# A change to a kernel

A Trainium2 kernel in raw Bass. Each change is traced through the code before it is run; then its result is given, and at the end why.

## The inputs

From the reference program:

~~~python
D_MODEL = 1024
BATCH = 1
SEQ = 512
DEPTH = 2
DEC_BATCH = 8
DEC_SEQ = 16
PAST_LEN = 256
CHUNK = 64
N_EVEN = (DEPTH + 1) // 2
N_ODD = DEPTH // 2
RMS_EPS = 1e-6
LN_EPS = 1e-5
CONF_DIM = 512
CONF_WIDTH = 31
SSD_HEADS = 8
SSD_HEAD_DIM = 64
SSD_DIM = SSD_HEADS * SSD_HEAD_DIM
SSD_STATE = 128
SSD_GROUPS = 2
SSD_CONV = 4
SSD_XBC = SSD_DIM + 2 * SSD_GROUPS * SSD_STATE
SSD_CHUNK = CHUNK
EV_PROJ = 2 * CONF_DIM + SSD_DIM + SSD_XBC + SSD_HEADS
EV_MIX = CONF_DIM + SSD_DIM
SC_DIM = 512
SC_WIDTH = 3
FOX_HEADS = 8
FOX_HEAD_DIM = 64
FOX_DIM = FOX_HEADS * FOX_HEAD_DIM
Q_BLOCK = 128
OD_PROJ = 3 * SC_DIM + 3 * FOX_DIM + FOX_HEADS
OD_MIX = SC_DIM + FOX_DIM
MEM_TOKENS = 256
MEM_HEADS = 4
MEM_HEAD_DIM = 128
MEM_DIM = MEM_HEADS * MEM_HEAD_DIM
FFN_DIM = -(-8 * D_MODEL // (3 * 256)) * 256
kernel_name = 'hybrid_stream_encoder_step'
~~~

The reference program's inputs, by name, type and shape:

~~~text
x_prompt: float32 [1, 512, 1024]
x_sample: float32 [8, 16, 1024]
state_conf_conv: float32 [1, 8, 30, 512]
state_ssd_conv: float32 [1, 8, 3, 1024]
state_ssd: float32 [1, 8, 8, 64, 128]
state_sconv: float32 [1, 8, 2, 512]
cache_fox_k: float32 [1, 8, 256, 8, 64]
cache_fox_v: float32 [1, 8, 256, 8, 64]
cache_fox_logf: float32 [1, 8, 256, 8]
cache_mem_k: float32 [2, 8, 256, 4, 128]
cache_mem_v: float32 [2, 8, 256, 4, 128]
mem_prompt: float32 [1, 256, 1024]
norm_mix_g: float32 [2, 1024]
norm_cross_g: float32 [2, 1024]
norm_mem_g: float32 [2, 1024]
norm_ffn_g: float32 [2, 1024]
ev_w_in: float32 [1, 1024, 2568]
ev_w_out: float32 [1, 1024, 1024]
conf_dw_w: float32 [1, 31, 512]
conf_dw_b: float32 [1, 512]
conf_ln_g: float32 [1, 512]
conf_ln_b: float32 [1, 512]
ssd_conv_w: float32 [1, 4, 1024]
ssd_conv_b: float32 [1, 1024]
ssd_dt_bias: float32 [1, 8]
ssd_a_log: float32 [1, 8]
ssd_d: float32 [1, 8]
ssd_norm_g: float32 [1, 512]
od_w_in: float32 [1, 1024, 3080]
od_w_out: float32 [1, 1024, 1024]
sconv_w: float32 [1, 3, 512]
fox_q_norm_g: float32 [1, 64]
fox_k_norm_g: float32 [1, 64]
fox_f_bias: float32 [1, 8]
xa_wq: float32 [2, 1024, 512]
xa_wk: float32 [2, 1024, 512]
xa_wv: float32 [2, 1024, 512]
xa_wo: float32 [2, 512, 1024]
xa_q_norm_g: float32 [2, 128]
xa_k_norm_g: float32 [2, 128]
ffn_w1: float32 [2, 1024, 2816]
ffn_w3: float32 [2, 1024, 2816]
ffn_w2: float32 [2, 2816, 1024]
~~~

## The kernel

This version passes the check below. Parts that the changes do not touch are left out, as marked.

~~~python
from contextlib import ExitStack
import numpy as np
import concourse.bass as bass
from concourse import mybir
F32 = mybir.dt.float32
F32R = mybir.dt.float32r
BF16 = mybir.dt.bfloat16
ALU = mybir.AluOpType
ACT = mybir.ActivationFunctionType
AX_X = mybir.AxisListType.X
P = 128
D = 1024
KD = D // P
SEQ, REQ, STEP = 512, 8, 16
NS = REQ * STEP
T = SEQ + NS
# ... lines 17 to 19 left out
PASSES = (4, 5, 5, 4, 4)
PLAIN = PASSES[0]
GK = max(PASSES)
CONF, CW = 512, 31
XBC, XW = 1024, 4
SC, SW = 512, 3
NH = 8
HD = 64
MH, MT = 4, 256
CPROMPT, CREQ = CW - 1 + SEQ, CW - 1 + STEP
CONF_ROW = CPROMPT + REQ * CREQ
XPROMPT, XREQ = XW - 1 + SEQ, XW - 1 + STEP
XBC_ROW = XPROMPT + REQ * XREQ
# ... lines 33 to 38 left out
RING = 4
WCH = 2048
# ... lines 41 to 50 left out
PAR = {}
# ... lines 52 to 65 left out
TILE0 = {k: v[0] for k, v in TILE.items() if k != "_"}
APPLIED, NORM, _a, _m = {}, [], 0, 0
# ... lines 68 to 74 left out
    APPLIED[_n] = _a
# ... lines 76 to 86 left out
        elif _n not in ADDS:
# ... lines 88 to 93 left out
CHUNKS, CHUNK, PIECE0 = [], {}, {"_": 0}
def _chunks(name, count, width, ends):
    CHUNK[name] = len(CHUNKS)
# ... lines 97 to 112 left out
USE = {_u: _i for _i, _u in enumerate(USES)}
# ... lines 114 to 146 left out
def xbc_tile(j):
    return TILE0["xbc"] + j
def fv_tile(c):
    return TILE0["fva"] + c if c < NCH - 1 else TILE0["fvb"]
def z_tile(j):
    return TILE0["z" + "ab"[j // 2]] + j % 2
FQK = [0, 4, 1, 5, 2, 6, 3, 7]
FOX = [("prompt", j, qt) for j in range(NH // 2) for qt in reversed(range(4))]
# ... lines 155 to 164 left out
NX = 10
# ... lines 166 to 169 left out
def build(nc, dram):
    ctx = ExitStack()
    with ctx:
        def sb(name, shape):
            return ctx.enter_context(nc.sbuf_tensor(name, shape, F32))
        def sem(name):
            return ctx.enter_context(nc.semaphore(name))
        const = sb("const", [P, CONST["_"]])
        par = sb("par", [P, PAR["_"]])
        def cst(name, rows=P):
            o, n = CONST[name]
            return const[0:rows, o:o + n]
        def cstb(name, rows=P):
            return cst(name, rows).bitcast(BF16)
# ... lines 184 to 189 stand in the diff
        ring = sb("ring", [P, RING, WCH])
        work = sb("work", [P, 4, T])
        sq = work[:, 0:2, :]
        with nc.sbuf_tensor("rstd_split", [P, 2, T], F32R) as rstd_r:
            pass
        rstd = sb("rstd", [P, 2, T])
        tmp = work[:, 2:4, :]
# ... lines 197 to 208 left out
        ARENA = 24064
        with nc.sbuf_tensor("front", [P, KD * T + ARENA], F32) as front:
# ... lines 211 to 223 left out
        def overlay(name, at, *shape):
            with ExitStack() as over:
                if at:
                    over.enter_context(nc.sbuf_tensor(name + "_room", [P, at], F32))
                return over.enter_context(nc.sbuf_tensor(name, [P, *shape], F32R))
# ... lines 229 to 231 left out
        od_rows_r = overlay("od_rows", ODD, 8 * T)
        od_w = overlay("od_weights", OD_W, 2, KD, P)
        fox_hi = overlay("fox_high", FQK_AT, 4, T)
        fox_low = overlay("fox_low", FV_AT + NCH * 512, 2, T)
        fv_hi = overlay("fv_high", FV_HI, KD, 512)
        ev_lo = overlay("ev_low", 0, KD, T)
# ... lines 238 to 243 stand in the diff
        with nc.sbuf_tensor("front_r", [P, KD * T + ARENA], F32R) as front_r:
            def split_rows(at, *shape):
                n = int(np.prod(shape))
                return front_r[:, KD * T + at:KD * T + at + n].rearrange("p (s k t) -> p s k t", s=shape[0], k=shape[1])
        hs = ctx.enter_context(nc.sbuf_tensor("h_split", [P, 2, KD, T], F32R))
        ctx.enter_context(nc.sbuf_tensor("rows_room", [P, GS_AT - 2 * KD * T], F32R))
        gs = ctx.enter_context(nc.sbuf_tensor("g_split", [P, 2, GK, T], F32R))
        ws = ctx.enter_context(nc.sbuf_tensor("w_split", [P, 2, 2, KD * P], F32R))
# ... lines 252 to 266 left out
        aglu = r(4, CONF_ROW)
        xbcp = r(KD, XBC_ROW)
        scan_room = r.at
        zs = r(4, T)
        memx = arena[:, scan_room:scan_room + KD * MT].rearrange("p (k m) -> p k m", k=KD)
        acc = r(4, T)
# ... lines 273 to 357 left out
        def fv_piece(i):
            half = slice(4 * (i % 2), 4 * (i % 2) + 4)
            src = ring[:, (CHUNK["fv"] + i // 2) % RING, :].rearrange("p (k n) -> p k n", k=KD)[:, half]
            return src, fv_hi[:, half, i // 2 * 256:(i // 2 + 1) * 256], fv_low(i // 2)[:, half]
        def evout_piece(i):
            at = (CHUNK["evout"] + i // 2) % RING
# ... lines 364 to 369 stand in the diff
                       for w in (ring, ring_r))
            return src, od_w[:, i % 2], lo
        gate = [work[:, 2, :], work[:, 3, :]]
# ... lines 373 to 375 left out
        FLOG_ROWS = 64 + 32 + NH
# ... lines 377 to 385 left out
        G = [ctx.enter_context(nc.psum_tensor(f"G{i}", [P, 1024], F32)) for i in range(2)]
# ... lines 387 to 389 left out
        HT = T // 2
        GF = [G[i][:, 512 - HT:512 + HT] for i in range(2)]
# ... lines 392 to 408 left out
        od_rows_hi, od_rows, od_high, od_split = map(sem, ("od_rows_hi", "od_rows", "od_high", "od_split"))
        op_high, op_low, sum_ready, up_done = map(sem, ("op_high", "op_low", "sum_ready", "up_done"))
        row_norm, row_sum, row_diff, row_high, row_low = map(
            sem, ("row_norm", "row_sum", "row_diff", "row_high", "row_low"))
        a_read, b_read, copied, c11_read, c12_read, c22_ready, g_left = map(
# ... lines 414 to 419 stand in the diff
        wo_high, wo_split = sem("wo_high"), sem("wo_split")
        rtok_done, fv_high_done, fv_split, wf_ready = map(sem, ("rtok_done", "fv_high_done", "fv_split", "wf_ready"))
        h_hi, q_eps, silu = map(sem, ("h_hi", "q_eps", "silu"))
        ones_in, const_in, par_in, mem_in, pads_in = map(
            sem, ("ones_in", "const_in", "par_in", "mem_in", "pads_in"))
        x_in = [sem(f"x_in{i}") for i in range(KD // 2)]
        chunk_in = [sem(f"chunk_in{i}") for i in range(RING)]
        tile_done = sem("tile_done")
        read = [sem(f"read{i}") for i in range(2)]
# ... lines 429 to 433 left out
        added = sem("added")
        stat_read, rstd_ready = sem("stat_read"), sem("rstd_ready")
# ... lines 436 to 442 stand in the diff
        scan_x, scan_b, scan_l, scan_e, scan_y, scan_s, scan_run = map(
            sem, ("scan_x", "scan_b", "scan_l", "scan_e", "scan_y", "scan_s", "scan_run"))
        btok_ready, lm_ready, ee_ready, run_off = map(sem, ("btok_ready", "lm_ready", "ee_ready", "run_off"))
        xdt_ready, xdte_ready, pm_ready, y_read, state_ready = map(
            sem, ("xdt_ready", "xdte_ready", "pm_ready", "y_read", "state_ready"))
        skip_ready, crun_ready, run_decayed, run_state, run_added = map(
# ... lines 449 to 451 left out
        fox_done, fox_neg, fox_exp, fox_norm = map(sem, ("fox_done", "fox_neg", "fox_exp", "fox_norm"))
        turn_done, turn_read, value_done, value_read = map(
            sem, ("turn_done", "turn_read", "value_done", "value_read"))
        neg_ready, prob_ready, qblk_ready = map(sem, ("neg_ready", "prob_ready", "qblk_ready"))
# ... lines 456 to 458 left out
        sc_out = sem("sc_out")
        y_out, last_done, last_read = map(sem, ("y_out", "last_done", "last_read"))
# ... lines 461 to 469 stand in the diff
            eng.wait_ge(read[n % 2], n // 2 + 1)
        def padded(buf, j, pad, prompt, req, off):
            a = buf[:, j, off:off + SEQ]
            b = buf[:, j, prompt:prompt + REQ * req].rearrange("p (r t) -> p r t", r=REQ)
            return a, b[:, :, off:off + STEP]
        def piece(name, u, s):
# ... lines 476 to 481 left out
            parts = [split_weights(name, s, part).rearrange("p (k n) -> p k n", k=KD) for part in range(2)]
# ... lines 483 to 508 left out
        def up_operand(l, f, i):
            if f < PLAIN:
                w = ring[:, CHUNK[f"up{l}", f] % RING, :].rearrange("p (k n) -> p k n", k=KD)
                hi, lo = (ws[:, i, part, :].rearrange("p (k n) -> p k n", k=KD) for part in range(2))
# ... lines 513 to 544 left out
        def runs(ap):
            return ap.rearrange("p (r t) -> p r t", r=REQ)
        @block.sync
        def _(sp):
# ... lines 549 to 551 left out
            def load(c, idx, free):
                array, _, width, _ = CHUNKS[c]
# ... lines 554 to 567 left out
            sp.dma_start(const[:, EARLY:], dram["const"][:, EARLY:]).then_inc(const_in, 16)
            def short_conv_states():
                sp.wait_ge(sc_in, 16 * 4)
                for j in range(4):
                    read_wait(sp, TILE0["cgu"] + 2 * j + 1)
                    sp.dma_start(dram["o_sc_p"][:, j], cgu[:, j, SEQ:SEQ + SW - 1]).then_inc(sc_out, 16)
                    sp.dma_start(dram["o_sc_s"][:, j], cgu[:, j, SPROMPT:].rearrange(
                        "p (r t) -> p r t", r=REQ)[:, :, STEP:]).then_inc(sc_out, 16)
            for c in range(2, len(CHUNKS)):
                if c == CHUNK["fqk"]:
# ... lines 578 to 583 stand in the diff
                    sp.dma_start(dram["o_y"][:, j, 0:HT], x[:, j, 0:HT]).then_inc(y_out, 16)
                sp.wait_ge(down_read, LAYERS * DOWNS - KD + j + 1)
                at = HT if j == KD - 1 else 0
                sp.dma_start(dram["o_y"][:, j, at:T], x[:, j, at:T]).then_inc(y_out, 16)
            sp.wait_ge(y_out, 16 * (KD + 1))
        @block.gpsimd
        def _(pool):
            stores = [0]
            def store(dst, src, early=False):
                pool.dma_start(dst, src).then_inc(early_outs if early else outs, 16)
                stores[0] += not early
# ... lines 595 to 597 left out
            for j in range(4):
                pool.dma_start(aglu[:, j, CPROMPT:].rearrange("p (r t) -> p r t", r=REQ)[:, :, 0:CW - 1],
                               dram["conf_state"][:, j]).then_inc(pads_in, 16)
            for j in range(KD):
                pool.dma_start(xbcp[:, j, XPROMPT:].rearrange("p (r t) -> p r t", r=REQ)[:, :, 0:XW - 1],
                               dram["xbc_state"][:, j]).then_inc(pads_in, 16)
            def memory_keys(l):
                for i in range(l * MH, (l + 1) * MH):
                    key = mkT[:, l, i % MH, :]
                    pool.wait_ge(rstd_ready, i + (3 if l else 2))
                    nc.gpsimd.tensor_tensor(key, key, rstd[:, (i + (0 if l else 1)) % 2, 0:MT], ALU.mult).then_inc(pool_self, 1)
# ... lines 609 to 632 stand in the diff
            read_wait(pool, TILE0["mv1"])
            read_wait(pool, TILE0["mv1"] + 1)
            store(dram["o_mv"], mv[:, :, :, :])
            pool.wait_ge(state_ready, NCH - 1)
            store(dram["o_ssd_p"], hT)
            for i in range(2, 8):
                pool.wait_ge(ev_high, i - 1)
                src, hi, lo = evout_piece(i)
                nc.gpsimd.tensor_tensor(lo, src, hi.bitcast(F32), ALU.subtract).then_inc(ev_split, 1)
# ... lines 642 to 653 left out
            def output_low(l, i):
                pool.wait_ge(wo_high, 4 * l + i + 1)
                src, hi, lo = wo_chunk(l, i)
# ... lines 657 to 681 left out
            def low_part(q):
                pool.wait_ge(high, PIECE0["cgu"] + q + 1)
                name, u, s = PIECES1[q]
                src, hi, lo = piece(name, u, s)
# ... lines 686 to 743 left out
        def _(pe):
            nsq, nready, nstat = [0], [0], [0]
            nS, nQ = [0, 0], [0, 0]
            def mm(out, lhsT, rhs, start, stop, **kw):
                return nc.tensor.matmul(out, lhsT, rhs, start=start, stop=stop, **kw)
            def chunk(c):
                pe.wait_ge(chunk_in[c % RING], 16 * (c // RING + 1))
                return c % RING
            def begin(n, before=None):
                pe.wait_ge(read[n % 2], n // 2 if before is None else before)
                return G[n % 2]
            def project(n, wslot, col, KT, rhs, cols=256, width=T, normed=None, halfway=None, scaled=None):
                out = begin(n)
                wide = min(512, width)
                for k in range(KT):
                    if normed is not None:
                        pe.wait_ge(applied, normed + k)
                    if scaled is not None:
                        pe.wait_ge(scaled, k + 1)
                    w = ring[:, wslot, k * cols + col:k * cols + col + P]
                    first, last = k == 0, k == KT - 1
                    m = mm(out[:, 0:wide], w, rhs(k)[:, 0:wide], first, last)
                    if width > 512:
                        m = mm(out[:, 512:width], w, rhs(k)[:, 512:width], first, last)
                    if halfway is not None and k == KT // 2 - 1:
                        m.then_inc(halfway, 1)
                m.then_inc(tile_done, 1)
            def split_product(n, slot, p, KT, rhs, weights="up", before=None, normed=None, start=0, stop=True):
# ... lines 772 to 775 left out
                for k in range(KT):
                    if normed is not None:
                        pe.wait_ge(applied, normed + k)
                    for wpart, xpart in ((0, 0), (0, 1), (1, 0)):
                        w = split_weights(weights, slot, wpart)[:, k * P:(k + 1) * P]
                        for f in range(2):
                            fr = slice(f * HT, (f + 1) * HT)
# ... lines 783 to 786 left out
            def rows(buf):
                return lambda k: buf[:, k, :]
# ... lines 789 to 811 left out
            def projections(name, tiles, KT, rhs, cols=256, after=None, norm=None):
                normed = APPLIED[norm] - KD + 1 if norm else None
                for n in range(tiles):
                    if n % 2 == 0:
                        s = chunk(CHUNK[name] + n // 2)
                    project(TILE0[name] + n, s, n % 2 * P, KT, rhs, cols=cols, normed=None if n else normed)
                    if after:
                        after(n)
            def residual_stat(name, width=T):
                pe.wait_ge(added, ADDED0[name] + KD - 2)
# ... lines 822 to 835 stand in the diff
                read_wait(pe, n_parts)
                pe.wait_ge(const_in, 16)
                mm(out[0:NH, 0:512], cst("d8"), parts[:, 0:512], True, True)
                mm(out[0:NH, 512:T], cst("d8"), parts[:, 512:T], True, True).then_inc(tile_done, 1)
            def frame_major(n, lhs, sa, sc, beside):
# ... lines 841 to 853 left out
            def memory_keys(l):
                for n in range(4):
                    if n % 2 == 0:
                        s = chunk(CHUNK[f"mk{l}"] + n // 2)
                    project(TILE0[f"mk{l}"] + n, s, n % 2 * P, KD, lambda k: memh[:, l, k, :], width=MT,
                            normed=1 if l and n == 0 else None, scaled=mem_scaled if l == 0 and n == 0 else None)
                    if l == 0 and n == 1:
                        total = rstd[:, nstat[0] % 2, :]
                        last = sq[:, 1, :]
# ... lines 863 to 866 left out
                        for m2 in range(2):
                            fr = slice(m2 * P, (m2 + 1) * P)
# ... lines 869 to 878 left out
            def memory_values(l):
                sa, sc = chunk(CHUNK[f"mv{l}"]), chunk(CHUNK[f"mv{l}"] + 1)
                beside = [{}, {}] if l else [{2: lambda: key_stat(0, 2), 5: lambda: key_stat(0, 3)},
                                             {5: lambda: residual_stat("x")}]
                for m2 in range(2):
                    frame_major(TILE0[f"mv{l}"] + m2, lambda k: memh[:, l, k, m2 * P:(m2 + 1) * P], sa, sc, beside[m2])
            def conv_stat(adds):
                pe.wait_ge(conv_added, adds)
# ... lines 887 to 901 stand in the diff
            out = begin(n)
            pe.wait_ge(const_in, 16)
            pe.wait_ge(de_ready, 1)
            for v in range(2):
                for c in range(NCH):
                    at = (v * NCH + c) * NH
# ... lines 908 to 916 stand in the diff
                fr = slice(c * P, (c + 1) * P)
                pe.wait_ge(btok_ready, c)
                for j in range(4):
                    m = nc.tensor.transpose(scan_X[:, j * P:(j + 1) * P], xbcc[:, j, fr], ident)
# ... lines 921 to 945 left out
            def scan_outputs(c):
                fr, b = slice(c * P, (c + 1) * P), c % 2
# ... lines 948 to 1441 left out
        def _(act):
            nsq, nsum, nstat, nself = [0], [0], [0], [0]
            def A(*a, **k):
                return nc.scalar.activation(*a, **k)
# ... lines 1446 to 1473 left out
            def evacuate(dst, n, func=ACT.Copy, width=T, out=G):
                tile_wait(act, n)
                A(dst, out[n % 2][:, 0:width], func).then_inc(read[n % 2], 1)
# ... lines 1477 to 1494 left out
            def high_part(name, u, s, done, count, i=0):
# ... lines 1496 to 1499 left out
                src, hi, _ = piece(name, u, s)
# ... lines 1501 to 1507 left out
            def operand_high(l, f, i):
# ... lines 1509 to 1513 left out
                src, hi, _ = up_operand(l, f, i)
                A(hi, src, ACT.Copy).then_inc(op_high, 1)
            def down_high(l, p, j):
# ... lines 1517 to 1519 left out
                src, hi, _ = piece(name, j, j % 2)
# ... lines 1521 to 1526 left out
            def memory_scales():
# ... lines 1528 to 1531 left out
                A(r, QF[:, 0:MT], ACT.Ln, scale=1.0 / D, bias=small[:, 0:1]).then_inc(stat_read, 1)
                act.wait_ge(stat_read, nstat[0])
                own(A(mem_eps, r, ACT.Exp))
                A(r, r, ACT.Exp, scale=-0.5).then_inc(rstd_ready, 1)
            def memory_values(l, m2):
                if l:
                    evacuate(mv[:, l, m2, :], TILE0[f"mv{l}"] + m2, width=512)
                    return
# ... lines 1540 to 1547 stand in the diff
                n, key = TILE0["mk0"] + j, mkT[:, 0, j, :]
                evacuate(key, n, width=MT)
                if j == 1:
                    memory_scales()
                read_wait(act, n)
                square(key, MT)
                if j == 2:
                    inv_std(1, 1.0 / P, 5, MT)
            for j in range(1, 4):
                inv_std(1, 1.0 / P, 5, MT)
# ... lines 1558 to 1586 stand in the diff
            A(dtb[:, 2, :], dtb[:, 2, :], ACT.Ln, bias=small[0:NH, 2:3]).then_inc(dt_log, 1)
# ... lines 1588 to 1614 stand in the diff
            tile_wait(act, n)
# ... lines 1616 to 1621 stand in the diff
            act.wait_ge(h_free, 1)
            for k in range(4):
                act.wait_ge(applied, APPLIED["var"] - 3 + k)
                A(h[:, k, :], acc[:, k, :], ACT.Silu, scale=pr("lng", k), bias=pr("lnb", k)).then_inc(mixed, 1)
            z_gate(3)
            log_exp_table()
            act.wait_ge(early_outs, 16 * EARLY_OUTS)
            act.wait_ge(outs, 16 * CONV_OUTS)
            RUN = NCH - 1
            def chunk_squares(c):
                fr = slice(c * P, (c + 1) * P)
# ... lines 1633 to 1665 left out
            def evout_high(i):
                c = CHUNK["evout"] + i // 2
                if i >= 4:
                    tile_wait(act, TILE0["evout"] + i - 2)
                act.wait_ge(chunk_in[c % RING], 16 * (c // RING + 1))
                src, hi, _ = evout_piece(i)
# ... lines 1672 to 1679 left out
            def cross_and_ffn(l):
                act.wait_ge(outs, 16 * (ODD_OUTS if l else SCAN_OUTS))
                first = NX * l
# ... lines 1683 to 1925 left out
        def _(dve):
# ... lines 1927 to 1967 left out
            def low_row(out, j, gain, rows):
                dve.wait_ge(h_hi, rows + j + 1)
                hi, lo = (out[part][j] if isinstance(out, list) else out[:, part, j, :] for part in range(2))
# ... lines 1971 to 1973 left out
            def low_part(name, u, s, i=0):
                dve.wait_ge(high, i * (2 * RING) + (PIECE0[name] + 2 * u + s + 1))
                src, hi, lo = piece(name, u, s)
# ... lines 1977 to 2002 left out
            for k in range(KD):
                v.scalar_tensor_tensor(out=memh[:, 1, k, :], in0=memx[:, k, :], scalar=pr("mem1", k),
                                       in1=rstd[:, 0, 0:MT], op0=ALU.mult, op1=ALU.mult).then_inc(applied, 1)
            add_key_eps(2)
            add_key_eps(3)
            nnorm[0] += 5
            for i in range(KD // 2):
# ... lines 2010 to 2016 stand in the diff
                tile_wait(dve, n)
                v.tensor_scalar(dtb[:, 1, :], G[n % 2][0:NH, 0:T], pr("dtb", 0, NH), None, ALU.add)\
                    .then_inc(read[n % 2], 1)
                read_wait(dve, n)
                v.scalar_tensor_tensor(out=dtb[:, 2, :], in0=dtb[:, 1, :], scalar=-1.0, in1=dtb[:, 1, :],
                                       op0=ALU.mult, op1=ALU.max).then_inc(dt_abs, 1)
            def subtract_mean():
                m = nnorm[0]
                dve.wait_ge(rstd_ready, m + 1)
                for k in range(4):
                    v.tensor_tensor(acc[:, k, :], acc[:, k, :], rstd[:, m % 2, :], ALU.subtract)\
                        .then_inc(applied, 1)
                nnorm[0] += 1
# ... lines 2030 to 2046 stand in the diff
            for j in range(4):
                n = TILE0["glu"] + 2 * j
# ... lines 2049 to 2061 stand in the diff
                dve.wait_ge(mk_applied, NORM[m - 2][1])
                for k in range(1, 4):
                    ready(k)
# ... lines 2065 to 2071 stand in the diff
                dve.wait_ge(const_in, 16)
                v.tensor_copy(hot[:, 0:NH], cst("d8"))
                v.tensor_scalar(hot[:, NH:2 * NH], cst("d8"), -1.0, None, ALU.mult)
# ... lines 2075 to 2099 left out
            for j in range(KD):
                if j == 3:
                    subtract_mean()
                if j == 4:
# ... lines 2104 to 2122 stand in the diff
            for k in range(4):
                v.tensor_tensor(acc[:, k, :], acc[:, k, :], rstd[:, m % 2, :], ALU.mult).then_inc(applied, 1)
            nnorm[0] += 1
            read_wait(dve, TILE0["tok"])
            dve.wait_ge(early_outs, 16 * EARLY_OUTS)
            dve.wait_ge(outs, 16 * CONV_OUTS)
# ... lines 2129 to 2146 left out
            def scan_results(c):
                fr, b = slice(c * P, (c + 1) * P), c % 2
# ... lines 2149 to 2195 left out
            def cross_and_ffn(l):
# ... lines 2197 to 2403 left out
                def down_low(p, j):
                    name = f"down{l}{p}"
                    dve.wait_ge(high, PIECE0[name] + j + 1)
                    src, hi, lo = piece(name, j, j % 2)
                    v.tensor_tensor(lo, src, hi.bitcast(F32), ALU.subtract).then_inc(split, 1)
                for p, n in enumerate(PASSES):
# ... lines 2410 to 2414 left out
                    last = p == len(PASSES) - 1
# ... lines 2416 to 2439 left out
            def run_state_sums(step):
                g = 4 * (step // 2) + step % 2
                rows = h0T[:, g:g + 3:2, :]
# ... lines 2443 to 2449 left out
            def evout_rows(j):
                if j == 0:
                    dve.wait_ge(ev_used, 2)
                    evout_low_rows(range(4, 6))
                    tile_wait(dve, TILE0["evout"] + 1)
                    evout_low_rows(range(6, KD))
                query_row(0, "evout", j)
# ... lines 2457 to 2462 stand in the diff
            cross_and_ffn(0)
            m = nnorm[0]
            odd_std, odd_var = rstd[:, m % 2, :], rstd[:, (m + 1) % 2, :]
            nnorm[0] += 1
            def fv_low_part(i):
                dve.wait_ge(fv_high_done, i + 1)
                src, hi, lo = fv_piece(i)
                v.tensor_tensor(lo, src, hi.bitcast(F32), ALU.subtract).then_inc(fv_split, 1)
# ... lines 2471 to 2713 left out
    par = np.zeros((P, PAR["_"]), f32)
# ... lines 2715 to 2725 left out
    put("cw", taps(a["conf_dw_w"][0]))
# ... lines 2727 to 2729 left out
    put("xw", taps(a["ssd_conv_w"][0]))
# ... lines 2731 to 2788 left out
    dram = {k[3:]: nc.dram_tensor(k, v.shape, F32, kind="ExternalInput").ap() for k, v in arrays.items()}
    for k, s in out_shapes.items():
        dram[k] = nc.dram_tensor(k, s, F32, kind="ExternalOutput").ap()
# ... lines 2792 to 2813 left out
~~~

## The check

Each version is built for the chip and then run in the instruction-level simulator with its race detector on. The run must end, and the outputs must be finite and agree with the reference within bounds. A version can fail by a data race, a semaphore race, a deadlock, NaN or inf, wrong values, a read of memory that it has not written, or a refusal by the build. The simulator fills memory that was never written with NaN and refuses most reads of bytes that still belong to an earlier tile.

## Change 1, to the kernel above

~~~diff
--- before.py
+++ after.py
@@ -184,6 +184,8 @@
         def pr(name, i=0, rows=P):
             o = PAR[name][0] + i
             return par[0:rows, o:o + 1]
+        with nc.sbuf_tensor("resid_split", [P, KD, T], F32R) as x_hi:
+            pass
         x = sb("resid", [P, KD, T])
         with nc.sbuf_tensor("ring_split", [P, RING, WCH], F32R) as ring_r:
             pass
@@ -238,6 +240,13 @@
         EV_AT = 4 * CONF_ROW + KD * XBC_ROW
         ev_hi = overlay("ev_high", KD * T + EV_AT, KD, T)
         ev_w = overlay("ev_weights", KD * T + ARENA - 2 * KD * P, 2, KD, P)
+        ZS_AT = 4 * CONF_ROW + KD * XBC_ROW
+        XBCC_AT = ZS_AT + 8 * T
+        SPARE_AT = XBCC_AT + 2 * KD * MT
+        assert SPARE_AT + KD * P <= XBCC_AT + KD * T
+        in_w = overlay("in_weights", KD * T + ZS_AT, 2, KD, P)
+        in_w_spare = overlay("in_weights_spare", KD * T + SPARE_AT, KD, P)
+        in_w_last = overlay("in_weights_last", KD * T + REQ * 512, KD, P)
         rows7 = overlay("ffn_rows", 0, PRODUCTS, 2, 4, T // 2)
         raw7 = front[:, 0:GS_AT].rearrange("p (o s k t) -> p o s k t", o=PRODUCTS, s=2, k=4)
         raw14 = front[:, 0:GS_AT].rearrange("p (o k t) -> p o k t", o=2 * PRODUCTS, k=4)
@@ -364,6 +373,18 @@
             src, lo = (w[:, at, :].rearrange("p (k n) -> p k n", k=KD)[:, :, i % 2 * P:(i % 2 + 1) * P]
                        for w in (ring, ring_r))
             return src, ev_w[:, i % 2], lo
+        EVEN = [("glu", i) for i in range(1, 8)] + [("xbc", i) for i in range(8)] + [("z", i) for i in range(4)]
+        def even_piece(q):
+            name, i = EVEN[q]
+            at = (CHUNK[name] + i // 2) % RING
+            src, lo = (w[:, at, :].rearrange("p (k n) -> p k n", k=KD)[:, :, i % 2 * P:(i % 2 + 1) * P]
+                       for w in (ring, ring_r))
+            hi = {("z", 2): in_w_spare[:, :, :], ("z", 3): in_w_last[:, :, :]}.get((name, i), in_w[:, i % 2])
+            return src, hi, lo
+        def even_tile(q):
+            name, i = EVEN[q]
+            return z_tile(i) if name == "z" else TILE0[name] + i
+        XBC0, Z0 = EVEN.index(("xbc", 0)), EVEN.index(("z", 0))
         def odout_piece(i):
             at = (CHUNK["odout"] + i // 2) % RING
             src, lo = (w[:, at, :].rearrange("p (k n) -> p k n", k=KD)[:, :, i % 2 * P:(i % 2 + 1) * P]
@@ -414,6 +435,8 @@
             sem, ("a_read", "b_read", "copied", "c11_read", "c12_read", "c22_ready", "g_left"))
         g_raw, g_high, g_ready, down_done, down_read = map(
             sem, ("g_raw", "g_high", "g_ready", "down_done", "down_read"))
+        in_rows_hi, in_rows_half, in_rows, in_high, in_low, in_split, first_tap, x_back = map(
+            sem, ("in_rows_hi", "in_rows_half", "in_rows", "in_high", "in_low", "in_split", "first_tap", "x_back"))
         ev_rows_hi, ev_used, ev_rows, ev_high, ev_split = map(
             sem, ("ev_rows_hi", "ev_used", "ev_rows", "ev_high", "ev_split"))
         mem_scaled, mem_tok, mem_key_eps = map(sem, ("mem_scaled", "mem_tok", "mem_key_eps"))
@@ -436,7 +459,7 @@
         applied = sem("applied")
         mk_applied, pool_self = sem("mk_applied"), sem("pool_self")
         small_ready, outs = sem("small_ready"), sem("outs")
-        conv, xconv, xbc_done = sem("conv"), sem("xconv"), sem("xbc_done")
+        conv, xfirst, xconv, xbc_done = map(sem, ("conv", "xfirst", "xconv", "xbc_done"))
         mixed, conv_added, h_free, early_outs = map(sem, ("mixed", "conv_added", "h_free", "early_outs"))
         dt_abs, dt_log, cs_ready, de_ready = map(sem, ("dt_abs", "dt_log", "cs_ready", "de_ready"))
         state_in, gated, gn_squared, gn_added = map(sem, ("state_in", "gated", "gn_squared", "gn_added"))
@@ -461,9 +484,11 @@
         sc_in, flog_in, f_abs, f_log, f_ready, gbc = map(
             sem, ("sc_in", "flog_in", "f_abs", "f_log", "f_ready", "gbc"))
         block = ctx.enter_context(nc.Block())
-        EARLY_OUTS, CONV_OUTS = 8 + 2, 14
+        EARLY_OUTS, CONV_OUTS = 8 + 6, 10
         SCAN_OUTS = CONV_OUTS + 2 + 2
         ODD_OUTS = SCAN_OUTS + 3
+        TAPS = [(j, w, i) for j in range(4) for w in range(1, CW) for i in range(2)]
+        TAP = {tap: at for at, tap in enumerate(TAPS)}
         def tile_wait(eng, n):
             eng.wait_ge(tile_done, n + 1)
         def read_wait(eng, n):
@@ -578,6 +603,10 @@
                     short_conv_states()
                 idx = CHUNKS[c][1]
                 load(c, slice(idx, idx + 1), slot_free(c))
+                if c == CHUNK["evout"] + 3:
+                    tile_wait(sp, z_tile(3))
+                    for k in range(0, KD, 2):
+                        sp.dma_start(x[:, k:k + 2, :], dram["x"][:, k:k + 2, :]).then_inc(x_back, 16)
             for j in range(KD):
                 if j == KD - 1:
                     sp.wait_ge(last_read, 1)
@@ -609,24 +638,36 @@
                     pool.wait_ge(pool_self, i + 1)
                     nc.gpsimd.tensor_scalar(key, key, pr(f"xk{l}"), 1.0, ALU.mult, ALU.mult)\
                         .then_inc(mk_applied, 1)
+            def even_low(q):
+                pool.wait_ge(in_high, q + 1)
+                src, hi, lo = even_piece(q)
+                nc.gpsimd.tensor_tensor(lo, src, hi.bitcast(F32), ALU.subtract).then_inc(in_split, 1)
             memory_keys(0)
             pool.wait_ge(pads_in, 16 * 12)
+            even_low(2)
             for j in range(4):
+                for q in ((3,), (4, 5), (6,), ())[j]:
+                    even_low(q)
                 read_wait(pool, TILE0["glu"] + 2 * j + 1)
                 store(dram["o_conf_p"][:, j], aglu[:, j, SEQ:SEQ + CW - 1], early=True)
                 store(dram["o_conf_s"][:, j], aglu[:, j, CPROMPT:].rearrange(
                     "p (r t) -> p r t", r=REQ)[:, :, STEP:], early=True)
             memory_keys(1)
+            even_low(XBC0)
+            even_low(XBC0 + 1)
             for j in range(KD):
                 if j == 6:
                     pool.wait_ge(early_outs, 16 * EARLY_OUTS)
-                    pool.wait_ge(conv, 8 * CW)
+                    pool.wait_ge(conv, len(TAPS))
                     pool.wait_ge(xbc_done, 1)
                     pool.dma_start(h0T, dram["ssd_state"]).then_inc(state_in, 16)
                 read_wait(pool, xbc_tile(j))
-                store(dram["o_xbc_p"][:, j], xbcp[:, j, SEQ:SEQ + XW - 1], early=j == 0)
+                store(dram["o_xbc_p"][:, j], xbcp[:, j, SEQ:SEQ + XW - 1], early=j <= 2)
                 store(dram["o_xbc_s"][:, j], xbcp[:, j, XPROMPT:].rearrange(
-                    "p (r t) -> p r t", r=REQ)[:, :, STEP:], early=j == 0)
+                    "p (r t) -> p r t", r=REQ)[:, :, STEP:], early=j <= 2)
+                even_low(XBC0 + j + 2)
+            for i in range(2, 4):
+                even_low(Z0 + i)
             stores_landed()
             pool.wait_ge(mk_applied, LAYERS * MH)
             store(dram["o_mk"], mkT[:, :, :, :])
@@ -822,14 +863,35 @@
                 nready[0] += KD - 1
                 stat(0, 2, ones, width, src=rstd[:, nstat[0] % 2, :])
                 stat(1, 2, ones, width)
-            def narrow(n, wname, rows_of):
+            def narrow(n, wname, *parts):
                 out = begin(n)
                 pe.wait_ge(par_in if wname == "wdt" else wf_ready, 16 if wname == "wdt" else 1)
+                steps = [(rows_of, k) for rows_of in parts for k in range(KD)]
+                for at, (rows_of, k) in enumerate(steps):
+                    q, o = k % 4, PAR[wname][0] + k * NH
+                    first, last = at < 4, at >= len(steps) - 4
+                    rows, w = slice(32 * q, 32 * q + 32), par[:, o:o + 32]
+                    mm(out[rows, 0:512], w, rows_of[:, k, 0:512], first, last, tile_position=(0, 32 * q))
+                    m = mm(out[rows, 512:T], w, rows_of[:, k, 512:T], first, last, tile_position=(0, 32 * q))
+                m.then_inc(tile_done, 1)
+            def even_split(q):
+                n = even_tile(q)
+                begin(n)
+                out = GF[n % 2]
+                if q < 2:
+                    pe.wait_ge(in_low, q + 1)
+                else:
+                    pe.wait_ge(in_split, q - 1)
+                _, w_hi, w_lo = even_piece(q)
                 for k in range(KD):
-                    q, o = k % 4, PAR[wname][0] + k * NH
-                    rows, w = slice(32 * q, 32 * q + 32), par[:, o:o + 32]
-                    mm(out[rows, 0:512], w, rows_of[:, k, 0:512], k < 4, k >= 4, tile_position=(0, 32 * q))
-                    m = mm(out[rows, 512:T], w, rows_of[:, k, 512:T], k < 4, k >= 4, tile_position=(0, 32 * q))
+                    if q == 0:
+                        pe.wait_ge(in_rows, k + 1)
+                    for part, (w, rhs) in enumerate(((w_hi, x_hi), (w_hi, ev_lo), (w_lo, x_hi))):
+                        for f in range(2):
+                            fr = slice(f * HT, (f + 1) * HT)
+                            m = mm(out[:, fr], w[:, k, :], rhs[:, k, fr], k + part == 0, k == KD - 1 and part == 2)
+                    if q == len(EVEN) - 1 and k == KD // 2 - 1:
+                        m.then_inc(h_free, 1)
                 m.then_inc(tile_done, 1)
             def narrow_sum(n, n_parts, parts):
                 out = begin(n)
@@ -887,15 +949,19 @@
                 stat(0, 1, ones, src=rstd[:, nstat[0] % 2, :])
             memory_keys(0)
             memory_values(0)
-            projections("glu", 8, KD, rows(h), norm="mix0")
-            narrow(TILE0["dtp"], "wdt", h)
+            project(TILE0["glu"], chunk(CHUNK["glu"]), 0, KD, rows(h), normed=APPLIED["mix0"] - KD + 1, halfway=in_rows_half)
+            for q in range(XBC0):
+                even_split(q)
+            narrow(TILE0["dtp"], "wdt", x, h)
             memory_keys(1)
             narrow_sum(TILE0["dt"], TILE0["dtp"], dt_parts)
             memory_values(1)
-            projections("xbc", 8, KD, rows(h), after=lambda n: n == 5 and conv_stat(3))
-            s = chunk(CHUNK["z"])
+            for n in range(8):
+                even_split(XBC0 + n)
+                if n == 5:
+                    conv_stat(3)
             for n in range(2):
-                project(z_tile(n), s, n % 2 * P, KD, rows(h))
+                even_split(Z0 + n)
             nready[0] += 4
             conv_stat(6)
             n = TILE0["tok"]
@@ -908,9 +974,8 @@
                     nc.tensor.transpose(out[:, at:at + NH], dtb[:, 1 + v, c * P:(c + 1) * P], ident[0:NH, 0:NH])
             mm(out[:, 512:512 + NSEG * NH], ones[0:NH, :], cdiag[:, :, :].rearrange("p a b -> p (a b)"), True, True)\
                 .then_inc(tile_done, 1)
-            s = chunk(CHUNK["z"] + 1)
             for n in range(2, 4):
-                project(z_tile(n), s, n % 2 * P, KD, rows(h), halfway=h_free if n == 3 else None)
+                even_split(Z0 + n)
             RUN, CSK = NCH - 1, 64 + NH
             hotb, selb = cstb("hotb", CSK), cstb("selb", CSK)
             def scan_ahead(c):
@@ -1540,8 +1605,9 @@
                 n = TILE0["mv0"] + m2
                 tile_wait(act, n)
                 A(mv[:, 0, m2, :], G[n % 2][:, 0:512], ACT.Copy, scale=mem_rtok[:, m2:m2 + 1]).then_inc(read[n % 2], 1)
-            def memory(l):
+            def memory(l, beside):
                 head_norms(lambda j: mkT[:, l, j, :], TILE0[f"mk{l}"], 4, 1.0 / P, MT)
+                beside()
                 for m2 in range(2):
                     memory_values(l, m2)
             for j in range(4):
@@ -1558,29 +1624,72 @@
             for k in range(KD):
                 act.wait_ge(x_in[k // 2], 16)
                 square(x[:, k, :])
+            def even_high(q):
+                name, i = EVEN[q]
+                c = CHUNK[name] + i // 2
+                act.wait_ge(chunk_in[c % RING], 16 * (c // RING + 1))
+                if (name, i) == ("z", 3):
+                    act.wait_ge(xconv, 2 * (XW - 1) * 3)
+                    act.wait_ge(early_outs, 16 * EARLY_OUTS)
+                elif q >= 2 and (name, i) != ("z", 2):
+                    tile_wait(act, even_tile(q - 2))
+                src, hi, _ = even_piece(q)
+                A(hi, src, ACT.Copy).then_inc(in_high, 1)
+            def conv_first(j):
+                n = TILE0["glu"] + 2 * j + 1
+                act.wait_ge(par_in, 16)
+                act.wait_ge(small_ready, 3)
+                act.wait_ge(pads_in, 16 * 12)
+                read_wait(act, n)
+                prompt, requests = padded(aglu, j, 0, CPROMPT, CREQ, 0)
+                A(acc[:, j, 0:SEQ], prompt, ACT.Identity, scale=pr("cw", j * CW), bias=pr("cb", j))
+                A(runs(acc[:, j, SEQ:T]), requests, ACT.Identity, scale=pr("cw", j * CW), bias=pr("cb", j))\
+                    .then_inc(first_tap, 1)
             memory_values(0, 0)
+            act.wait_ge(applied, APPLIED["mem"])
+            even_high(0)
             residual_inv_std(2)
             memory_values(0, 1)
+            for k in range(KD):
+                act.wait_ge(applied, APPLIED["mem"] + k + 1)
+                A(x_hi[:, k, :], h[:, k, :], ACT.Copy).then_inc(in_rows_hi, 1)
+            even_high(1)
             t0 = TILE0["glu"]
             for j in range(4):
                 if j >= 2:
                     read_wait(act, t0 + 2 * (j - 2) + 1)
-                evacuate(tmp[:, j % 2, :], t0 + 2 * j, ACT.Sigmoid)
+                evacuate(tmp[:, j % 2, :], t0 + 2 * j, ACT.Sigmoid, out=GF if j else G)
+                for q in ((2,), (3, 4), (5, 6), ())[j]:
+                    even_high(q)
+                if j < 3:
+                    conv_first(j)
             act.wait_ge(par_in, 16)
             evacuate(dt_parts, TILE0["dtp"])
+            conv_first(3)
             log_exp_table()
-            memory(1)
+            memory(1, lambda: [even_high(XBC0 + i) for i in range(2)])
             def xbc_rows(j):
                 n = xbc_tile(j)
                 tile_wait(act, n)
                 a, b = padded(xbcp, j, XW - 1, XPROMPT, XREQ, XW - 1)
-                A(a, G[n % 2][:, 0:SEQ], ACT.Copy)
-                A(b, runs(G[n % 2][:, SEQ:T]), ACT.Copy).then_inc(read[n % 2], 1)
+                A(a, GF[n % 2][:, 0:SEQ], ACT.Copy)
+                A(b, runs(GF[n % 2][:, SEQ:T]), ACT.Copy).then_inc(read[n % 2], 1)
+                even_high(XBC0 + j + 2)
+            def xbc_first(j):
+                read_wait(act, xbc_tile(j))
+                if j >= 2:
+                    act.wait_ge(xbc_done, j - 1)
+                prompt, requests = padded(xbcp, j, 0, XPROMPT, XREQ, 0)
+                tap, bias = pr("xw", j * XW), pr("xb", j)
+                A(tmp[:, j % 2, 0:SEQ], prompt, ACT.Identity, scale=tap, bias=bias)
+                A(runs(tmp[:, j % 2, SEQ:T]), requests, ACT.Identity, scale=tap, bias=bias).then_inc(xfirst, 1)
             def xbc_silu(j):
-                act.wait_ge(xconv, 2 * XW * (j + 1))
+                act.wait_ge(xconv, 2 * (XW - 1) * (j + 1))
                 A(xbcc[:, j, :], tmp[:, j % 2, :], ACT.Silu).then_inc(xbc_done, 1)
             def z_gate(j):
-                evacuate(zs[:, j, :], z_tile(j), ACT.Silu)
+                evacuate(zs[:, j, :], z_tile(j), ACT.Silu, out=GF)
+                if j < 2:
+                    even_high(Z0 + j + 2)
             act.wait_ge(dt_abs, 1)
             own(A(dtb[:, 2, :], dtb[:, 2, :], ACT.Exp, scale=-1.0))
             A(small[0:NH, 3:4], pr("alog", 0, NH), ACT.Exp)
@@ -1588,27 +1697,34 @@
             act.wait_ge(applied, APPLIED["mem"])
             for j in range(6):
                 xbc_rows(j)
+                if j < 2:
+                    xbc_first(j)
             for j in range(2):
                 xbc_silu(j)
+                xbc_first(j + 2)
             r = sums(1)
             A(r, QF[:, 0:T], ACT.Copy).then_inc(stat_read, 1)
             act.wait_ge(stat_read, nstat[0])
             A(r, r, ACT.Copy, scale=1.0 / CONF).then_inc(rstd_ready, 1)
             xbc_silu(2)
+            xbc_first(4)
             xbc_rows(6)
             act.wait_ge(applied, APPLIED["mean"])
             for k in range(4):
                 square(acc[:, k, :])
             xbc_silu(3)
+            xbc_first(5)
             xbc_rows(7)
             z_gate(0)
             xbc_silu(4)
+            xbc_first(6)
             log_exp_table()
             act.wait_ge(cs_ready, 1)
             A(dtb[:, 2, :], dtb[:, 2, :], ACT.Exp, scale=-1.0).then_inc(de_ready, 1)
             nc.scalar.preload_act_table_set("silu_and_others")
             z_gate(1)
             xbc_silu(5)
+            xbc_first(7)
             log_exp_table()
             inv_std(1, 1.0 / CONF, eps=1)
             n = TILE0["tok"]
@@ -1616,6 +1732,7 @@
             A(toks[:, :, :, :].rearrange("p a b c -> p (a b c)"), G[n % 2][:, 0:2 * NCH * NH], ACT.Copy)
             A(decay[:, :, :].rearrange("p a b -> p (a b)"), G[n % 2][:, 512:512 + NSEG * NH], ACT.Exp)\
                 .then_inc(read[n % 2], 1)
+            tile_wait(act, z_tile(2))
             for j in range(6, KD):
                 xbc_silu(j)
             z_gate(2)
@@ -2010,7 +2127,24 @@
                 dve.wait_ge(x_in[i], 16)
             for j in range(KD):
                 add_square("x", j)
+            def even_low(q):
+                dve.wait_ge(in_high, q + 1)
+                src, hi, lo = even_piece(q)
+                v.tensor_tensor(lo, src, hi.bitcast(F32), ALU.subtract).then_inc(in_low, 1)
+            def in_row_low(k):
+                dve.wait_ge(in_rows_hi, k + 1)
+                if k < KD // 2:
+                    dve.wait_ge(in_rows_half, 1)
+                else:
+                    tile_wait(dve, TILE0["glu"])
+                v.tensor_tensor(ev_lo[:, k, :], h[:, k, :], x_hi[:, k, :].bitcast(F32), ALU.subtract).then_inc(in_rows, 1)
+            even_low(0)
             norm_x("mix0")
+            for k in range(KD // 2):
+                in_row_low(k)
+            even_low(1)
+            for k in range(KD // 2, KD):
+                in_row_low(k)
             nnorm[0] += 4
             def step_sizes():
                 n = TILE0["dt"]
@@ -2030,17 +2164,15 @@
             taps_done = [0]
             def conv_taps(count):
                 for at in range(taps_done[0], taps_done[0] + count):
-                    j, w, i = at // (2 * CW), at % (2 * CW) // 2, at % 2
+                    j, w, i = TAPS[at]
                     out = (acc[:, j, 0:SEQ], runs(acc[:, j, SEQ:T]))[i]
                     src = padded(aglu, j, 0, CPROMPT, CREQ, w)[i]
-                    tap = pr("cw", j * CW + w)
-                    if w == 0:
-                        ins = v.tensor_scalar(out, src, tap, pr("cb", j), ALU.mult, ALU.add)
+                    if w == 1:
+                        dve.wait_ge(first_tap, j + 1)
                     else:
-                        dve.wait_ge(conv, at - 1)
-                        ins = v.scalar_tensor_tensor(out=out, in0=src, scalar=tap, in1=out,
-                                                     op0=ALU.mult, op1=ALU.add)
-                    ins.then_inc(conv, 1)
+                        dve.wait_ge(conv, TAP[j, w - 1, i] + 1)
+                    v.scalar_tensor_tensor(out=out, in0=src, scalar=pr("cw", j * CW + w), in1=out,
+                                           op0=ALU.mult, op1=ALU.add).then_inc(conv, 1)
                 taps_done[0] += count
             dve.wait_ge(pads_in, 16 * 12)
             dve.wait_ge(small_ready, 3)
@@ -2049,13 +2181,13 @@
                 read_wait(dve, n)
                 tile_wait(dve, n + 1)
                 a, b = padded(aglu, j, CW - 1, CPROMPT, CREQ, CW - 1)
-                v.tensor_tensor(a, tmp[:, j % 2, 0:SEQ], G[(n + 1) % 2][:, 0:SEQ], ALU.mult)
-                v.tensor_tensor(b, runs(tmp[:, j % 2, SEQ:T]), runs(G[(n + 1) % 2][:, SEQ:T]), ALU.mult)\
+                v.tensor_tensor(a, tmp[:, j % 2, 0:SEQ], GF[(n + 1) % 2][:, 0:SEQ], ALU.mult)
+                v.tensor_tensor(b, runs(tmp[:, j % 2, SEQ:T]), runs(GF[(n + 1) % 2][:, SEQ:T]), ALU.mult)\
                     .then_inc(read[(n + 1) % 2], 1)
                 read_wait(dve, n + 1)
-                conv_taps(32 if j < 3 else 44)
+                conv_taps(28)
             step_sizes()
-            conv_taps(8 * CW - taps_done[0])
+            conv_taps(len(TAPS) - taps_done[0])
             def conv_sum(first, ready, part):
                 m = nnorm[0]
                 total = rstd[:, m % 2, :]
@@ -2065,7 +2197,7 @@
                     if k > 1:
                         dve.wait_ge(conv_added, first + k - 1)
                     v.tensor_tensor(total, part(0) if k == 1 else total, part(k), ALU.add).then_inc(conv_added, 1)
-            conv_sum(0, lambda k: dve.wait_ge(conv, 8 * CW), lambda k: acc[:, k, :])
+            conv_sum(0, lambda k: dve.wait_ge(conv, len(TAPS)), lambda k: acc[:, k, :])
             one = cst("ones", NH)[:, 0:1]
             def decay_sums():
                 dve.wait_ge(ones_in, 16)
@@ -2104,19 +2236,15 @@
                     decay_sums()
                     conv_sum(3, lambda k: dve.wait_ge(sq_ready, 24 + k + 1), lambda k: sq[:, k % 2, :])
                 read_wait(dve, xbc_tile(j))
-                if j >= 2:
-                    dve.wait_ge(xbc_done, j - 1)
+                dve.wait_ge(xfirst, j + 1)
                 out = (tmp[:, j % 2, 0:SEQ], runs(tmp[:, j % 2, SEQ:T]))
-                for w in range(XW):
+                for w in range(1, XW):
                     for i in range(2):
                         src = padded(xbcp, j, 0, XPROMPT, XREQ, w)[i]
-                        if w == 0:
-                            ins = v.tensor_scalar(out[i], src, pr("xw", j * XW), pr("xb", j), ALU.mult, ALU.add)
-                        else:
+                        if w > 1:
                             dve.wait_ge(xconv, done - 1)
-                            ins = v.scalar_tensor_tensor(out=out[i], in0=src, scalar=pr("xw", j * XW + w),
-                                                         in1=out[i], op0=ALU.mult, op1=ALU.add)
-                        ins.then_inc(xconv, 1)
+                        v.scalar_tensor_tensor(out=out[i], in0=src, scalar=pr("xw", j * XW + w),
+                                               in1=out[i], op0=ALU.mult, op1=ALU.add).then_inc(xconv, 1)
                         done += 1
             m = nnorm[0]
             dve.wait_ge(rstd_ready, m + 1)
@@ -2457,6 +2585,7 @@
                 if 2 <= j < 6:
                     run_state_sums(j - 2)
             n = TILE0["evout"]
+            dve.wait_ge(x_back, 16 * 4)
             dve.wait_ge(ev_used, 1)
             evout_low_rows(range(4))
             add_residual("evout", evout_rows, tmp[:, 0, :], GF, {i: G[(n + i) % 2][:, 0:T] for i in range(2)})
~~~

### Trace

1. Hunks in order.
 - `x_hi`: F32R alias of `x`.
 - Overlays `in_w`, `in_w_spare`, `in_w_last` over the arena.
 - `EVEN` pieces: q=0..6 glu1..7, 7..14 xbc0..7, 15..18 z0..3.
 - Ten new semaphores (the old three on one line become four).
 - `EARLY_OUTS` 14, `CONV_OUTS` 10; `TAPS`.
 - SP reloads `x` (`x_back`).
 - Pool: `even_low`, q≥2.
 - PE: `narrow` over parts, `even_split` into `GF`.
 - ACT: `even_high`, first taps, GF evacuations, a z2 wait.
 - DVE: `even_low` 0 and 1, `in_row_low`, shorter taps, GF sources, an `x_back` wait.

2. Overwriting the rows. ACT does `A(x_hi[:, k, :], h[:, k, :], ACT.Copy)` after `APPLIED["mem"] + k + 1`, so `norm_x` has finished with row k of `x`. The x squares are earlier on ACT, and the DVE sums precede `norm_x`. `ev_lo` lies at front offset 0, where `h` appears to lie. Does the in-place subtraction race with `project` of glu0, which reads `h`? Rows 0..3 wait `in_rows_half`, raised by the k=3 matmul; rows 4..7 wait glu0's tile. The Trainium skill on TensorE says matmuls complete in program order, so both signals cover the earlier reads. The PE waits `in_rows, k + 1` in q=0, so later pieces see all eight rows.

3. `narrow(TILE0["dtp"], "wdt", x, h)`. Now `x` holds the high part and `h` the low part; the sum restores the row. There are 16 steps, start on 0..3 and stop on 12..15, so each quadrant q gets one start and one stop. A one-part call gives first<4, last>=4, as before.

4. Weight counters. ACT order is 0, 1; 2; 3,4; 5,6; 7,8; then `xbc_rows(j)` gives 9..16; `z_gate(0)` 17, `z_gate(1)` 18. That is monotone, so `in_high, q+1` means piece q. Pool goes 2; 3; 4,5; 6; 7,8; 9..16; 17,18, matching `in_split, q - 1`. DVE does 0 and 1 through `in_low`.

5. High slots. `in_w[:, i % 2]`: glu3 (q=2) takes slot 1 and waits for glu1; xbc0 (q=7) takes slot 0 and waits for glu6; z1 (q=16) takes slot 1 and waits for xbc7. For q=0 and 1 the old bytes are `memx`: KD*MT = 2048 words, exactly the size of `in_w` at the same offset. ACT waits `applied, APPLIED["mem"]`, covering the layer-1 readers; the layer-0 scaling is consumed by the PE before mv0, which `memory_values(0, 0)` waits for.

6. `zs` shares those bytes. zs0 is words 0..639, inside slot 0, written after z0. zs1 is 640..1279, touching both slots, written after z1. zs2 and zs3 come later, and z2, z3 use other storage. No live weight is overwritten.

7. Spare: XBCC_AT+4096..5119, inside xbcc rows 6 (3840..4479) and 7. ACT writes those rows in `xbc_silu(6)` and `(7)`, after the new `tile_wait(act, z_tile(2))`. Can z2 finish by then? Its high is issued in `z_gate(0)`, its low after Pool's j=7, and its bank needs z1 read in `z_gate(1)`; all precede that wait.

8. Last: arena 4096..5119. CONF_ROW = 910 and XBC_ROW = 667, so xbcp rows 0..2 span 3640..5640 and are hit. ACT waits `xconv` 18 (rows 0..2 read) and 14 early stores. Those are 8 glu plus 6 for j≤2, matching `EARLY_OUTS`; the other 5*2 match `CONV_OUTS`. `h0T` apparently takes 8*512 = 4096 words below. Could a scan write hit these bytes before z3 ends? ACT's scan work follows `z_gate(3)`, and DVE operands produced by the PE follow z3 there. DVE's lines just after the `outs` wait are left out, as is the scan layout; no printed line shows an early write.

9. PSUM windows. GF is columns 192..831; the halves are 192..511 and 512..831, one bank each, and each starts with its own `k + part == 0`. Readers: sigmoid uses G for j=0 and GF otherwise; the products with glu1,3,5,7, xbc and z all use GF.

10. Glu cycle. ACT j=1 waits for glu3 before q=4; glu3 needs `in_split` 1 from Pool's early q=2. ACT j=2 waits glu4 and glu5; these need splits 2 and 3, Pool's q=3 and q=4, whose highs are from j=1. glu6 needs q=5, then glu7 needs q=6 after Pool's read wait on glu3. `conv_first(j)` needs DVE's product j, which precedes `conv_taps` there. No cycle.

11. Taps. Four calls of 28 reach 112; row 1 begins at index 60, in the j=2 call, after `first_tap` 2 becomes possible. Total 4*30*2 = 240; both printed `conv` waits for the total use `len(TAPS)`. For w=2, `TAP[j,1,i]+1` names the same half's predecessor.

12. Xbc cycle. `xbc_first(0)` writes tmp after `conv_first(3)` saw the last glu product, so the sigmoid rows are spent. Later rows wait `xbc_done, j - 1`. Row 6's first tap follows silu 4, row 7's follows silu 5, both before `xbc_silu(6)`. DVE waits `xfirst, j + 1`; with 6 increments a row, w=2 at done=2 waits 1 and at done=3 waits 2. Pool at j=6 waits for `xbc_done` 1, which ACT reaches after `xbc_rows(5)`; xbc5's weights, q=12, were issued at j=3. z0's q=15 follows without needing anything from z0.

13. Restoring x. After loading evout chunk 3, SP waits for z3, the last `x_hi` reader, then issues 4 DMAs. DVE waits the full 64 before the residual add. That chunk's slot is four back, z's second chunk if the tables run as they read, so SP adds no new dependency on evout. `h_free` fires at z3's k=3, after ev_lo rows 0..3 are read, and ACT then writes h rows 0..3.

14. Operand legality: F32R copies on ACT, subtractions from SBUF on Pool, matmuls into one bank each. The total of semaphores cannot be formed from the printed lines.

15. No fault follows from the printed code. The riskiest access is the z3 weight in `in_w_last` over live xbcp rows, closed by `act.wait_ge(xconv, 2 * (XW - 1) * 3)` and the early-store wait; the remaining doubt is unseen scan writes there. The forecast is a pass.

Verdict before the run: it passes the check (chance of passing: 75 in 100).

### Result

The version read memory that it had not written, or went out of bounds.

~~~text
RuntimeError: Attempt to read data for sbuf tensor resid (id: 9) accessed memory that's potentially conflicting with
  - resid_split (line 187, 
~~~

## Trying a fix

The message, cut after "resid_split (line 187,", says that a read through `resid`, the tensor `x`, met bytes that `resid_split`, the alias `x_hi`, owns. ACT copies row k of `h` into `x_hi[:, k, :]`, so those bytes change owner. The printed read before SP's reload is `narrow(TILE0["dtp"], "wdt", x, h)`, whose first eight steps read rows 0 to 7 through `x`; the change's added argument set this off. The next eight have the same slip: DVE wrote `ev_lo`, but they read it through `h`, likely a view of `front`. A repair has to read both parts through the tensors that wrote them, as F32 to match `par`. The call is the one place; copying the rows back would destroy operands that later pieces need.

~~~diff
--- before.py
+++ after.py
@@ -953,5 +953,5 @@
             for q in range(XBC0):
                 even_split(q)
-            narrow(TILE0["dtp"], "wdt", x, h)
+            narrow(TILE0["dtp"], "wdt", x_hi[:, :, :].bitcast(F32), ev_lo[:, :, :].bitcast(F32))
             memory_keys(1)
             narrow_sum(TILE0["dt"], TILE0["dtp"], dt_parts)
~~~

Both parts are now read under the names that wrote them, at the same addresses and as F32, so the products and waits stay as they were. `q == 0` already waits for all eight `in_rows`. SP writes `x` again before the residual add reads it, so that read is sound. No count or space changes. The doubt is a later fault that this one hid, most likely a left-out scan access over `in_w_last`; a pass is likelier than not. Chance of passing: 72 in 100.

The patched version passed the check.

The pass confirms that the refused read was the one in `narrow`. The patch only quiets the check: the program, which was not run on a chip, reads the same bytes in the same order as before. It gives up no overlap and no part of the change. The `ev_lo` argument rests on a guess about left-out lines, that `h` is a view of `front`, and was not tested alone.

## Why change 1 failed

The rule comes from the stated check: the simulator refuses most reads of bytes that still belong to an earlier tile. It goes by the name that last wrote them, even where the bits are the wanted ones.

Addresses, bits and order were already right, so by the code only the checker objects.

Before the change, `narrow` took `h` alone, and the printed lines made no alias of `x`.

The trace in hindsight. Step 3 went wrong. It quoted `narrow(TILE0["dtp"], "wdt", x, h)` and reasoned that "`x` holds the high part and `h` the low part", checking the sum and the start and stop flags but not the tensor name through which the bytes are read. Step 1 had already noted that `x_hi` is an alias of `x`, and step 2 followed the write through it.

Beside that call, `in_row_low` reads the same rows as `x_hi[:, k, :].bitcast(F32)`, and `even_split` uses `x_hi` and `ev_lo`. Step 13's reload writes `x` again under its own name, but only after z3, too late for `narrow`.

Step 1 also miscounts: the diff adds nine semaphores, eight in the new `map` plus `xfirst`, not ten. Step 15's "No fault follows from the printed code" is false: the copies into `x_hi`, the `narrow` call and the check's rule are all printed. It named the z3 weight as the riskiest access; the patched version passes with that access unchanged.

To carry over. When a change rewrites a buffer through another tensor laid over the same bytes, list every later read of those bytes up to the next rewrite and check that each goes through the tensor that wrote them, or a bitcast of it, even where address, bits and order are right.
